# A change to a kernel

A Trainium2 kernel in Tile. Each change is traced through the code before it is run; then its result is given, and at the end why.

## The inputs

From the reference program:

~~~python
D_MODEL = 1024
BATCH = 1
SEQ = 1024
DEPTH = 2
MIX_WIDTH = D_MODEL
A_HEADS = 4
A_HEAD_DIM = MIX_WIDTH // 2 // A_HEADS
A_WIDTH = A_HEADS * A_HEAD_DIM
B_HEADS = 4
B_HEAD_DIM = MIX_WIDTH // 2 // B_HEADS
B_WIDTH = B_HEADS * B_HEAD_DIM
IN_AB = A_WIDTH + 2 * B_WIDTH
CONV_WIDTH = 31
POOL_WINDOWS = (2, 4, 8, 16)
C_GROUPS = len(POOL_WINDOWS)
C_GROUP_DIM = D_MODEL // C_GROUPS
D_FF = int(math.ceil((8 * D_MODEL / 3) / 256) * 256)
N_EVEN = (DEPTH + 1) // 2
N_ODD = DEPTH // 2
RMS_EPS = 1e-6
LN_EPS = 1e-5
kernel_name = "hybrid_fnet_conformer_poolformer_encoder"
_drawn_inputs = setup_inputs
def setup_inputs(seed: int = 0) -> dict:
    key = jax.random.key(seed)
    ks = jax.random.split(key, 20)
    f32 = jnp.float32
    nrm = lambda k, shape, fan_in: jax.random.normal(k, shape, f32) * (fan_in ** -0.5)
    gain = lambda k, shape: 1.0 + 0.05 * jax.random.normal(k, shape, f32)
    return {
        "x": jax.random.normal(ks[0], (BATCH, SEQ, D_MODEL), f32),
        "norm_mix_g": gain(ks[1], (DEPTH, D_MODEL)),
        "norm_ffn_g": gain(ks[2], (DEPTH, D_MODEL)),
        "w_in_ab": nrm(ks[3], (N_EVEN, D_MODEL, IN_AB), D_MODEL),
        "fnet_map": nrm(ks[4], (N_EVEN, A_HEADS, A_HEAD_DIM, A_HEAD_DIM), A_HEAD_DIM),
        "conv_w": nrm(ks[5], (N_EVEN, CONV_WIDTH, B_WIDTH), CONV_WIDTH),
        "conv_b": 0.02 * jax.random.normal(ks[6], (N_EVEN, B_WIDTH), f32),
        "conv_ln_g": gain(ks[7], (N_EVEN, B_WIDTH)),
        "conv_ln_b": 0.02 * jax.random.normal(ks[8], (N_EVEN, B_WIDTH), f32),
        "w_out_ab": nrm(ks[9], (N_EVEN, MIX_WIDTH, D_MODEL), MIX_WIDTH),
        "pool_map": nrm(ks[10], (N_ODD, C_GROUPS, C_GROUP_DIM, C_GROUP_DIM), C_GROUP_DIM),
        "pool_scale": 1.0 + 0.1 * jax.random.normal(ks[11], (N_ODD, D_MODEL), f32),
        "ffn_w_gate": nrm(ks[12], (DEPTH, D_MODEL, D_FF), D_MODEL),
        "ffn_w_up": nrm(ks[13], (DEPTH, D_MODEL, D_FF), D_MODEL),
        "ffn_w_down": nrm(ks[14], (DEPTH, D_FF, D_MODEL), D_FF),
        "final_g": gain(ks[15], (D_MODEL,)),
    }
def setup_inputs(seed=0):
    import zlib
    import numpy as np
    out = dict(_drawn_inputs(seed))
    spreads = {}
    factors = {'conv_b': 3.744, 'conv_ln_b': 7.314}
    for name, (base, spread) in spreads.items():
        noise = np.random.default_rng([zlib.crc32(name.encode()), seed]).standard_normal(out[name].shape)
        drawn = base * np.exp(spread * noise) if base else spread * noise
        out[name] = __import__('jax').numpy.asarray(drawn.astype(out[name].dtype))
    for name, factor in factors.items():
        out[name] = (out[name] * factor).astype(out[name].dtype)
    return out
~~~

## The kernel

This version passes the check below.

~~~python
import math
from contextlib import ExitStack
import numpy as np
import concourse.bass as bass
import concourse.tile as tile
from concourse import mybir
from concourse._compat import with_exitstack
F32 = mybir.dt.float32
F32R = mybir.dt.float32r
AF = mybir.ActivationFunctionType
ALU = mybir.AluOpType
PSUM = bass.MemoryType.PSUM
P = 128
S = 1024
D = 1024
KD = D // P
FF = 2816
NF = FF // P
TH = 512
TAPS = 31
PAD = TAPS // 2
UW = S + 2 * PAD
GROUPS = [4, 4, 4, 4, 4, 2]
WINDOWS = (2, 4, 8, 16)
RMS_EPS = 1e-6
LN_EPS = 1e-5
HALVES = (slice(0, TH), slice(TH, S))
V_MIX, V_FFN, V_FIN, V_CB, V_LG, V_LB, V_PS = 0, 16, 32, 40, 44, 48, 52
NV = 60
@with_exitstack
def trunk(ctx: ExitStack, tc: tile.TileContext, xT, vecs, cw, w_in, w_out, fmap, pmap,
          wg, wu, wd, cen_m, dft_h, dft_l, seq_h, seq_l, out):
    nc = tc.nc
    const = ctx.enter_context(tc.tile_pool(name="const", bufs=1))
    psum = ctx.enter_context(tc.tile_pool(name="psum", bufs=1, space=PSUM))
    arena = ctx.enter_context(tc.tile_pool(name="arena", bufs=1))
    def big(name, dt=F32, shape=(P, 1024)):
        return arena.tile(list(shape), dt, tag="big", name=name, bufs=30)
    def wide(name, cols=UW, dt=F32):
        return arena.tile([P, cols], dt, tag="wide", name=name, bufs=4)
    def half(name, dt=F32):
        return arena.tile([P, TH], dt, tag="half", name=name, bufs=14)
    def bank():
        return psum.tile([P, TH], F32, tag="ps", name="ps", bufs=6)
    TT = nc.vector.tensor_tensor
    STT = nc.vector.scalar_tensor_tensor
    vec = const.tile([P, NV], F32, name="vec")
    nc.scalar.dma_start(vec, vecs)
    cwt = const.tile([P, 4, TAPS], F32, name="cwt")
    nc.scalar.dma_start(cwt, cw)
    ones = const.tile([P, P], F32, name="ones")
    nc.vector.memset(ones, 1.0 / P)
    onesd = const.tile([P, P], F32, name="onesd")
    nc.vector.memset(onesd, 1.0 / D)
    cen = const.tile([P, P], F32, name="cen")
    nc.scalar.dma_start(cen, cen_m)
    eps = const.tile([P, 2], F32, name="eps")
    nc.vector.memset(eps[:, 0:1], RMS_EPS)
    nc.vector.memset(eps[:, 1:2], LN_EPS)
    gneg = const.tile([P, NV], F32, name="gneg")
    nc.vector.tensor_scalar(out=gneg, in0=vec, scalar1=-0.5, scalar2=None, op0=ALU.mult)
    def split(hi, lo, src, eng=None):
        nc.scalar.copy(hi, src)
        (eng or nc.vector).tensor_tensor(out=lo, in0=src, in1=hi.bitcast(F32), op=ALU.subtract)
    def mm3(ps, lhs, rhs, start, stop):
        (lh, ll), (rh, rl) = lhs, rhs
        nc.tensor.matmul(ps, lh, rh, start=start, stop=False)
        nc.tensor.matmul(ps, lh, rl, start=False, stop=False)
        nc.tensor.matmul(ps, ll, rh, start=False, stop=stop)
    def load_w(src, cols=1024, eng=None):
        raw = arena.tile([P, 1024], F32, tag="raw", name="raw", bufs=3)
        nc.sync.dma_start(raw[:, :cols], src)
        wh = arena.tile([P, 1024], F32R, tag="w", name="wh", bufs=6)
        wl = arena.tile([P, 1024], F32R, tag="w", name="wl", bufs=6)
        split(wh[:, :cols], wl[:, :cols], raw[:, :cols], eng)
        return wh, wl
    def wslice(w, i):
        return w[0][:, i * P:(i + 1) * P], w[1][:, i * P:(i + 1) * P]
    def rsqrt2(ps, e):
        y, v = half("y"), half("v")
        nc.scalar.activation(y, ps, AF.Abs_reciprocal_sqrt, bias=eps[:, e:e + 1])
        STT(out=v, in0=ps, scalar=(RMS_EPS, LN_EPS)[e], in1=y, op0=ALU.add, op1=ALU.mult)
        TT(out=v, in0=v, in1=y, op=ALU.mult)
        STT(out=v, in0=v, scalar=-3.0, in1=y, op0=ALU.add, op1=ALU.mult)
        return v
    def sq_acc(acc, src, first):
        if first:
            nc.scalar.activation(acc, src, AF.Square)
        else:
            sq = half("sq")
            nc.scalar.activation(sq, src, AF.Square)
            TT(out=acc, in0=acc, in1=sq, op=ALU.add)
    def inv_from(acc):
        ps = bank()
        nc.tensor.matmul(ps, onesd, acc, start=True, stop=True)
        return rsqrt2(ps, 0)
    def inv_rms(xs, t):
        acc = half("acc")
        for k in range(KD):
            sq_acc(acc, xs[k][:, HALVES[t]], k == 0)
        return inv_from(acc)
    gx_h = [big(f"gxh{k}", F32R) for k in range(KD)]
    gx_l = [big(f"gxl{k}", F32R) for k in range(KD)]
    def load_x(t):
        hs = HALVES[t]
        acc = half("acc")
        for k in range(KD):
            xin = half("xin")
            nc.sync.dma_start(xin, xT[k][:, hs])
            g = gneg[:, V_MIX + k:V_MIX + k + 1]
            nc.scalar.activation(gx_h[k][:, hs], xin, AF.Copy, scale=g)
            STT(out=gx_l[k][:, hs], in0=xin, scalar=g, in1=gx_h[k][:, hs].bitcast(F32),
                op0=ALU.mult, op1=ALU.subtract)
            sq_acc(acc, xin, k == 0)
        return inv_from(acc)
    def in_w(m):
        return load_w(w_in[m])
    def in_mm(w, t):
        ps = bank()
        for k in range(KD):
            mm3(ps, wslice(w, k), (gx_h[k][:, HALVES[t]], gx_l[k][:, HALVES[t]]), k == 0, k == KD - 1)
        return ps
    invs = [None, None]
    us = [wide(f"u{c}") for c in range(4)]
    for u in us:
        nc.gpsimd.memset(u[:, 0:PAD], 0.0)
        nc.gpsimd.memset(u[:, PAD + S:UW], 0.0)
    def vg(c, t, wv, wgt):
        pv, pg = in_mm(wv, t), in_mm(wgt, t)
        vt, g = half("vt"), half("g")
        TT(out=vt, in0=pv, in1=invs[t], op=ALU.mult)
        TT(out=g, in0=pg, in1=invs[t], op=ALU.mult)
        nc.scalar.activation(g, g, AF.Sigmoid)
        TT(out=us[c][:, PAD + t * TH:PAD + (t + 1) * TH], in0=vt, in1=g, op=ALU.mult)
    wv = in_w(4)
    invs[0] = load_x(0)
    wgt = in_w(8)
    vg(0, 0, wv, wgt)
    invs[1] = load_x(1)
    vg(0, 1, wv, wgt)
    for c in range(1, 4):
        w1 = in_w(4 + c), in_w(8 + c)
        for t in range(2):
            vg(c, t, *w1)
    df_hl = half("df_hl", F32R)
    df_h, df_l = df_hl[:, 0:2 * P], df_hl[:, 2 * P:4 * P]
    nc.gpsimd.dma_start(df_h, dft_h)
    nc.gpsimd.dma_start(df_l, dft_l)
    fm_h, fm_l = load_w(fmap, 512)
    tb_h = [big(f"tbh{i}", F32R, (P, 2, 4, P)) for i in range(2)]
    tb_l = [big(f"tbl{i}", F32R, (P, 2, 4, P)) for i in range(2)]
    for i in range(2):
        ps = bank()
        mm3(ps, (df_h[:, i * P:(i + 1) * P], df_l[:, i * P:(i + 1) * P]),
            (fm_h[:, :512], fm_l[:, :512]), True, True)
        psv = ps.rearrange("p (h e) -> p h e", h=4)
        for hh in range(2):
            pv = psv[:, 2 * hh:2 * hh + 2, :]
            nc.scalar.copy(tb_h[hh][:, :, i, :], pv)
            TT(out=tb_l[hh][:, :, i, :], in0=pv, in1=tb_h[hh][:, :, i, :].bitcast(F32), op=ALU.subtract)
    for dst in tb_h + tb_l:
        nc.vector.tensor_scalar(out=dst[:, :, 2:4, :], in0=dst[:, :, 0:2, :].bitcast(F32),
                                scalar1=-1.0, scalar2=None, op0=ALU.mult)
    sq_h, sq_l = [None] * 4, [None] * 4
    def load_seq(c):
        sq_h[c], sq_l[c] = big(f"sqh{c}", F32R), big(f"sql{c}", F32R)
        nc.gpsimd.dma_start(sq_h[c], seq_h[c])
        nc.gpsimd.dma_start(sq_l[c], seq_l[c])
    load_seq(0)
    load_seq(1)
    z_h, z_l = [], []
    for h in range(4):
        w = in_w(h)
        at = big("at")
        for t in range(2):
            TT(out=at[:, HALVES[t]], in0=in_mm(w, t), in1=invs[t], op=ALU.mult)
        zs = half("zs")
        z_h.append(big("zh", F32R))
        z_l.append(big("zl", F32R))
        q = [at[:, a * 256:(a + 1) * 256] for a in range(4)]
        z0, z1 = zs[:, 0:256], zs[:, 256:512]
        TT(out=z0, in0=q[0], in1=q[2], op=ALU.add)
        TT(out=z1, in0=q[1], in1=q[3], op=ALU.add)
        TT(out=q[0], in0=q[0], in1=q[2], op=ALU.subtract)
        TT(out=q[1], in0=q[1], in1=q[3], op=ALU.subtract)
        TT(out=q[2], in0=z0, in1=z1, op=ALU.add)
        TT(out=q[3], in0=z0, in1=z1, op=ALU.subtract)
        split(z_h[h], z_l[h], at)
    load_seq(2)
    load_seq(3)
    PLAN = ([(2, 1)], [(0, 1), (1, 2)], [(3, 1)], [(0, 1), (1, 0)])
    yb_h = [big(f"ybh{k}", F32R) for k in range(4)] + [None] * 4
    yb_l = [big(f"ybl{k}", F32R) for k in range(4)] + [None] * 4
    for cp in range(2):
        for h in range(4):
            yv_h = yb_h[h].rearrange("p (d c) -> p c d", c=4)
            yv_l = yb_l[h].rearrange("p (d c) -> p c d", c=4)
            wcs = []
            for c in (2 * cp, 2 * cp + 1):
                ps = bank()
                psv = ps.rearrange("p (j n) -> p j n", j=2)
                for j in range(2):
                    n = len(PLAN[c])
                    for i, (zi, tb) in enumerate(PLAN[c]):
                        o = zi * 256 + j * P
                        rhs = tuple(tt[h // 2][:, h % 2, tb:tb + 2, :].rearrange("p a e -> p (a e)")
                                    for tt in (tb_h, tb_l))
                        mm3(psv[:, j, :], (z_h[h][:, o:o + P], z_l[h][:, o:o + P]), rhs, i == 0, i == n - 1)
                wh, wl = half("wch", F32R), half("wcl", F32R)
                nc.scalar.copy(wh, ps)
                TT(out=wl, in0=ps, in1=wh.bitcast(F32), op=ALU.subtract)
                wcs.append((wh, wl))
            ps = bank()
            psv = ps.rearrange("p (c n) -> p c n", c=2)
            for ci, (wh, wl) in enumerate(wcs):
                c = 2 * cp + ci
                n = 0
                for j in range(2):
                    for r in range(2):
                        o = (j * 2 + r) * P
                        g = (r * 2 + j) * 256
                        mm3(psv[:, ci, :], (wh[:, o:o + P], wl[:, o:o + P]),
                            (sq_h[c][:, g:g + 256], sq_l[c][:, g:g + 256]), n == 0, n == 3)
                        n += 1
            nc.scalar.copy(yv_h[:, 2 * cp:2 * cp + 2, :], psv)
            TT(out=yv_l[:, 2 * cp:2 * cp + 2, :], in0=psv,
               in1=yv_h[:, 2 * cp:2 * cp + 2, :].bitcast(F32), op=ALU.subtract)
    xs = [big(f"x{k}") for k in range(KD)]
    for k in range(KD):
        nc.sync.dma_start(xs[k], xT[k])
    def op_one(hf, w, m, t):
        ks = range(4 * hf, 4 * hf + 4)
        ps = bank()
        for k in ks:
            mm3(ps, wslice(w, (k % 4) * 2 + m % 2),
                (yb_h[k][:, HALVES[t]], yb_l[k][:, HALVES[t]]), k == ks[0], k == ks[-1])
        TT(out=xs[m][:, HALVES[t]], in0=ps, in1=xs[m][:, HALVES[t]], op=ALU.add)
    for mp in range(4):
        w = load_w(w_out[mp])
        for m in (2 * mp, 2 * mp + 1):
            for t in range(2):
                op_one(0, w, m, t)
    def conv_dve(c):
        acc = psum.tile([P, S], F32, tag="acc", name="acc", bufs=1)
        cv = []
        for i in range(TAPS - 1):
            wv = cwt[:, c, i:i + 1]
            src = us[c][:, i:i + S]
            if i == 0:
                nc.vector.tensor_scalar(out=acc, in0=src, scalar1=wv,
                                        scalar2=vec[:, V_CB + c:V_CB + c + 1],
                                        op0=ALU.mult, op1=ALU.add)
            else:
                STT(out=acc, in0=src, scalar=wv, in1=acc, op0=ALU.mult, op1=ALU.add)
        for t in range(2):
            cv.append(half("cv"))
            o = TAPS - 1 + t * TH
            STT(out=cv[t], in0=us[c][:, o:o + TH], scalar=cwt[:, c, TAPS - 1:TAPS],
                in1=acc[:, HALVES[t]], op0=ALU.mult, op1=ALU.add)
        return cv
    def conv_pool(c):
        cv = []
        for t in range(2):
            a = half("cv")
            cv.append(a)
            for i in range(TAPS):
                wv = cwt[:, c, i:i + 1]
                src = us[c][:, i + t * TH:i + (t + 1) * TH]
                if i == 0:
                    nc.scalar.activation(a, src, AF.Identity, scale=wv, bias=vec[:, V_CB + c:V_CB + c + 1])
                else:
                    pr = arena.tile([P, TH], F32, tag="pr", name="pr", bufs=2)
                    nc.scalar.activation(pr, src, AF.Copy, scale=wv)
                    nc.gpsimd.tensor_tensor(out=a, in0=a, in1=pr, op=ALU.add)
        return cv
    def conv_ln(c, cv):
        yb_h[4 + c], yb_l[4 + c] = big(f"ybh{4 + c}", F32R), big(f"ybl{4 + c}", F32R)
        for t in range(2):
            hs = HALVES[t]
            ps = bank()
            nc.tensor.matmul(ps, cen, cv[t], start=True, stop=True)
            sq = half("sq")
            nc.scalar.activation(sq, ps, AF.Square)
            ps2 = bank()
            nc.tensor.matmul(ps2, ones, sq, start=True, stop=True)
            rs = rsqrt2(ps2, 1)
            TT(out=rs, in0=ps, in1=rs, op=ALU.mult)
            sv = half("sv")
            nc.scalar.activation(sv, rs, AF.Silu, bias=vec[:, V_LB + c:V_LB + c + 1],
                                 scale=gneg[:, V_LG + c:V_LG + c + 1])
            split(yb_h[4 + c][:, hs], yb_l[4 + c][:, hs], sv)
    cvs = [conv_pool(0)] + [None] * 3
    for c in range(1, 4):
        cvs[c] = conv_dve(c)
        conv_ln(c, cvs[c])
        if c == 1:
            conv_ln(0, cvs[0])
    for t in range(2):
        for mp in range(4):
            w = load_w(w_out[4 + mp])
            for m in (2 * mp, 2 * mp + 1):
                op_one(1, w, m, t)
    def ffn(layer):
        h_h = [big(f"hh{k}", F32R) for k in range(KD)]
        h_l = [big(f"hl{k}", F32R) for k in range(KD)]
        gcol = V_FFN + 8 * layer
        for t in range(2):
            inv = inv_rms(xs, t)
            for k in range(KD):
                hf = half("hf")
                STT(out=hf, in0=xs[k][:, HALVES[t]], scalar=gneg[:, gcol + k:gcol + k + 1],
                    in1=inv, op0=ALU.mult, op1=ALU.mult)
                split(h_h[k][:, HALVES[t]], h_l[k][:, HALVES[t]], hf)
        acts = {}
        def gate_up(f):
            g_w = load_w(wg[layer, f])
            u_w = load_w(wu[layer, f])
            alloc = wide if f % 4 == 0 else big
            a_h, a_l = alloc("ah", dt=F32R), alloc("al", dt=F32R)
            acts[f] = (a_h, a_l)
            for t in range(2):
                hs = HALVES[t]
                pg, pu = bank(), bank()
                for ps, w in ((pg, g_w), (pu, u_w)):
                    for k in range(KD):
                        mm3(ps, wslice(w, k), (h_h[k][:, hs], h_l[k][:, hs]), k == 0, k == KD - 1)
                s = half("s")
                nc.scalar.activation(s, pg, AF.Silu)
                TT(out=s, in0=pu, in1=s, op=ALU.mult)
                split(a_h[:, hs], a_l[:, hs], s)
        offs = [sum(GROUPS[:i]) for i in range(len(GROUPS))]
        def down(gi):
            gk = GROUPS[gi]
            base = offs[gi] * P * D
            def wload(mp):
                n = P * gk * 256
                src = wd[layer, base + mp * n:base + (mp + 1) * n].rearrange("(p q) -> p q", p=P)
                return load_w(src, gk * 256)
            def one(w, m, t):
                hs = HALVES[t]
                ps = bank()
                for i in range(gk):
                    a_h, a_l = acts[offs[gi] + i]
                    mm3(ps, wslice(w, i * 2 + m % 2), (a_h[:, hs], a_l[:, hs]), i == 0, i == gk - 1)
                TT(out=xs[m][:, hs], in0=ps, in1=xs[m][:, hs], op=ALU.add)
            if gi == len(GROUPS) - 1:
                for t in range(2):
                    for mp in range(4):
                        w = wload(mp)
                        for m in (2 * mp, 2 * mp + 1):
                            one(w, m, t)
            else:
                for mp in range(4):
                    w = wload(mp)
                    for m in (2 * mp, 2 * mp + 1):
                        for t in range(2):
                            one(w, m, t)
        ends = {offs[i] + GROUPS[i] - 1: i for i in range(len(GROUPS))}
        for f in range(NF):
            gate_up(f)
            if f - 1 in ends:
                down(ends[f - 1])
        down(len(GROUPS) - 1)
    ffn(0)
    invs = [inv_rms(xs, t) for t in range(2)]
    M = 8
    HW = S + 2 * M
    for g, w in enumerate(WINDOWS):
        pw = load_w(pmap[g], 512)
        pairs = []
        for kk in range(2):
            k = 2 * g + kk
            hp = wide("hp", HW)
            nc.gpsimd.memset(hp[:, 0:M], 0.0)
            nc.gpsimd.memset(hp[:, M + S:HW], 0.0)
            for t in range(2):
                STT(out=hp[:, M + t * TH:M + (t + 1) * TH], in0=xs[k][:, HALVES[t]],
                    scalar=gneg[:, V_MIX + 8 + k:V_MIX + 8 + k + 1], in1=invs[t],
                    op0=ALU.mult, op1=ALU.mult)
            cur, width, step = hp, HW, 1
            while step < w:
                nxt = wide("pw", HW)
                width -= step
                TT(out=nxt[:, 0:width], in0=cur[:, 0:width], in1=cur[:, step:step + width], op=ALU.add)
                cur, step = nxt, 2 * step
            off = M - w // 2
            d = big("pd")
            hv = hp[:, M:M + S]
            STT(out=d, in0=cur[:, off:off + S], scalar=1.0 / w, in1=hv, op0=ALU.mult, op1=ALU.subtract)
            for pos in list(range(w // 2)) + list(range(S - w // 2 + 1, S)):
                cnt = min(pos + w // 2, S) - max(pos - w // 2, 0)
                STT(out=d[:, pos:pos + 1], in0=cur[:, off + pos:off + pos + 1], scalar=1.0 / cnt,
                    in1=hv[:, pos:pos + 1], op0=ALU.mult, op1=ALU.subtract)
            dh, dl = big("dh", F32R), big("dl", F32R)
            split(dh, dl, d)
            pairs.append((dh, dl))
        for mi in range(2):
            m = 2 * g + mi
            for t in range(2):
                hs = HALVES[t]
                ps = bank()
                for kk in range(2):
                    mm3(ps, wslice(pw, kk * 2 + mi), (pairs[kk][0][:, hs], pairs[kk][1][:, hs]),
                        kk == 0, kk == 1)
                STT(out=xs[m][:, hs], in0=ps, scalar=vec[:, V_PS + m:V_PS + m + 1], in1=xs[m][:, hs],
                    op0=ALU.mult, op1=ALU.add)
    ffn(1)
    for t in range(2):
        hs = HALVES[t]
        inv = inv_rms(xs, t)
        for k in range(KD):
            o = half("o")
            STT(out=o, in0=xs[k][:, hs], scalar=gneg[:, V_FIN + k:V_FIN + k + 1], in1=inv,
                op0=ALU.mult, op1=ALU.mult)
            nc.sync.dma_start(out[k][:, hs], o)
def _round_f32r(a):
    b = np.ascontiguousarray(a, np.float32).view(np.uint32).astype(np.uint64)
    b = (b + 0x7FF + ((b >> 12) & 1)) & 0xFFFFF000
    return b.astype(np.uint32).view(np.float32)
def _pair(a):
    hi = _round_f32r(a.astype(np.float32))
    return hi, (a.astype(np.float32) - hi).astype(np.float32)
def _tables():
    i = np.arange(P)
    ang = 2.0 * np.pi * np.outer(i, i) / P
    norm = 1.0 / math.sqrt(S * P)
    dft = np.concatenate([np.sin(ang), np.cos(ang)], 1)
    b = np.arange(256)
    d = np.arange(256)
    blocks = []
    for c in range(4):
        th = 2.0 * np.pi * ((np.outer(b, 4 * d + c)) % S) / S
        for fn in (np.cos, np.sin):
            m = fn(th) * norm
            for j in range(2):
                blocks.append(m[j * P:(j + 1) * P])
    seq = np.concatenate(blocks, 1).reshape(P, 4, 1024).transpose(1, 0, 2)
    return _pair(dft) + _pair(seq)
def _cols(v):
    return np.ascontiguousarray(v.reshape(-1, P).T)
def kernel(**inputs):
    import concourse.bacc as _bacc
    from concourse.bass_utils import run_bass_kernel_spmd as _run
    f = {k: np.ascontiguousarray(v) for k, v in inputs.items()}
    a = {}
    a["xT"] = np.ascontiguousarray(f["x"][0].T).reshape(KD, P, S)
    a["vecs"] = np.concatenate(
        [_cols(f["norm_mix_g"]), _cols(f["norm_ffn_g"]), _cols(f["final_g"]), _cols(f["conv_b"]),
         _cols(f["conv_ln_g"]), _cols(f["conv_ln_b"]), _cols(f["pool_scale"])], 1)
    a["cw"] = np.ascontiguousarray(f["conv_w"][0].reshape(TAPS, 4, P).transpose(2, 1, 0))
    def tiles(w, mw):
        k, m = w.shape
        return np.ascontiguousarray(
            w.reshape(k // P, P, m // mw, mw).transpose(2, 1, 0, 3)).reshape(m // mw, P, k // P * mw)
    a["w_in"] = tiles(f["w_in_ab"][0], P)
    wo = f["w_out_ab"][0]
    a["w_out"] = np.concatenate([tiles(wo[:512], 256), tiles(wo[512:], 256)], 0)
    a["fmap"] = np.ascontiguousarray(f["fnet_map"][0].transpose(1, 0, 2)).reshape(P, 512)
    a["pmap"] = np.stack([tiles(f["pool_map"][0, g], 256)[0] for g in range(4)])
    a["wg"] = np.stack([tiles(f["ffn_w_gate"][l], P) for l in range(2)])
    a["wu"] = np.stack([tiles(f["ffn_w_up"][l], P) for l in range(2)])
    wd = []
    for l in range(2):
        parts, o = [], 0
        for g in GROUPS:
            parts.append(tiles(f["ffn_w_down"][l, o * P:(o + g) * P], 256).reshape(-1))
            o += g
        wd.append(np.concatenate(parts))
    a["wd"] = np.stack(wd)
    a["cen"] = (np.eye(P) - 1.0 / P).astype(np.float32)
    a["dft_h"], a["dft_l"], a["seq_h"], a["seq_l"] = _tables()
    nc = _bacc.Bacc("TRN2", target_bir_lowering=False, num_devices=1)
    arrays, args = {}, []
    for name, v in a.items():
        v = np.ascontiguousarray(v)
        arrays[f"in_{name}"] = v
        args.append(nc.dram_tensor(f"in_{name}", v.shape, mybir.dt.from_np(v.dtype), kind="ExternalInput").ap())
    args.append(nc.dram_tensor("out_0", (KD, P, S), F32, kind="ExternalOutput").ap())
    with tile.TileContext(nc) as tc:
        trunk(tc, *args)
    r = _run(nc, [arrays], core_ids=[0])
    got = np.asarray(r.results[0]["out_0"]).reshape(D, S)
    return np.ascontiguousarray(got.T).reshape(1, S, D)
~~~

## The check

Each version is built for the chip and then run in the instruction-level simulator with its race detector on. The run must end, and the outputs must be finite and agree with the reference within bounds. A version can fail by a data race, a semaphore race, a deadlock, NaN or inf, wrong values, a read of memory that it has not written, or a refusal by the build. The simulator fills memory that was never written with NaN and refuses most reads of bytes that still belong to an earlier tile. Tile gives a tile its slot at its first write; tiles of one tag take their slots in the order in which the code first writes them, while other ready work may be reordered; a deadlock over slots is found when the kernel is built. The race detector takes semaphore waits and drains, with what follows from them, as order. Queue order serves between TensorE's matmuls and transposes, except in the row-tile case below; on another engine it does not order a compute instruction's write after an earlier compute instruction's read, whatever the distance. It also counts as data races, when nothing orders them, two engines on one PSUM bank and 32-partition quadrant, reads included; two matmuls from different row tiles of one tiling mode into one bank and quadrant; and two Pool instructions in which different Q7 cores both read or both write the same 16 partitions, the cores being counted from each operand's start partition. A wait on an engine's compute instruction covers its earlier compute instructions. Most reads of SBUF or PSUM bytes last written under another tensor's name are refused, padding included.

## Change 1, to the kernel above

~~~diff
--- before.py
+++ after.py
@@ -39,21 +39,23 @@
     def wide(name, cols=UW, dt=F32):
         return arena.tile([P, cols], dt, tag="wide", name=name, bufs=4)
     def half(name, dt=F32):
-        return arena.tile([P, TH], dt, tag="half", name=name, bufs=14)
-    def bank():
-        return psum.tile([P, TH], F32, tag="ps", name="ps", bufs=6)
+        return arena.tile([P, TH], dt, tag="half", name=name, bufs=8)
+    def small(name, dt=F32):
+        return arena.tile([P, TH], dt, tag="ln", name=name, bufs=4)
+    def bank(tag="ps"):
+        return psum.tile([P, TH], F32, tag=tag, name=tag, bufs=4 if tag == "ps" else 2)
     TT = nc.vector.tensor_tensor
     STT = nc.vector.scalar_tensor_tensor
     vec = const.tile([P, NV], F32, name="vec")
-    nc.scalar.dma_start(vec, vecs)
+    nc.gpsimd.dma_start(vec, vecs)
     cwt = const.tile([P, 4, TAPS], F32, name="cwt")
-    nc.scalar.dma_start(cwt, cw)
+    nc.gpsimd.dma_start(cwt, cw)
     ones = const.tile([P, P], F32, name="ones")
     nc.vector.memset(ones, 1.0 / P)
     onesd = const.tile([P, P], F32, name="onesd")
     nc.vector.memset(onesd, 1.0 / D)
     cen = const.tile([P, P], F32, name="cen")
-    nc.scalar.dma_start(cen, cen_m)
+    nc.gpsimd.dma_start(cen, cen_m)
     eps = const.tile([P, 2], F32, name="eps")
     nc.vector.memset(eps[:, 0:1], RMS_EPS)
     nc.vector.memset(eps[:, 1:2], LN_EPS)
@@ -67,17 +69,17 @@
         nc.tensor.matmul(ps, lh, rh, start=start, stop=False)
         nc.tensor.matmul(ps, lh, rl, start=False, stop=False)
         nc.tensor.matmul(ps, ll, rh, start=False, stop=stop)
-    def load_w(src, cols=1024, eng=None):
-        raw = arena.tile([P, 1024], F32, tag="raw", name="raw", bufs=3)
-        nc.sync.dma_start(raw[:, :cols], src)
+    def load_w(src, cols=1024, eng=None, q=nc.sync):
+        raw = arena.tile([P, 1024], F32, tag="raw", name="raw", bufs=2)
+        q.dma_start(raw[:, :cols], src)
         wh = arena.tile([P, 1024], F32R, tag="w", name="wh", bufs=6)
         wl = arena.tile([P, 1024], F32R, tag="w", name="wl", bufs=6)
         split(wh[:, :cols], wl[:, :cols], raw[:, :cols], eng)
         return wh, wl
     def wslice(w, i):
         return w[0][:, i * P:(i + 1) * P], w[1][:, i * P:(i + 1) * P]
-    def rsqrt2(ps, e):
-        y, v = half("y"), half("v")
+    def rsqrt2(ps, e, alloc):
+        y, v = alloc("y"), alloc("v")
         nc.scalar.activation(y, ps, AF.Abs_reciprocal_sqrt, bias=eps[:, e:e + 1])
         STT(out=v, in0=ps, scalar=(RMS_EPS, LN_EPS)[e], in1=y, op0=ALU.add, op1=ALU.mult)
         TT(out=v, in0=v, in1=y, op=ALU.mult)
@@ -91,9 +93,9 @@
             nc.scalar.activation(sq, src, AF.Square)
             TT(out=acc, in0=acc, in1=sq, op=ALU.add)
     def inv_from(acc):
-        ps = bank()
+        ps = bank("lnp")
         nc.tensor.matmul(ps, onesd, acc, start=True, stop=True)
-        return rsqrt2(ps, 0)
+        return rsqrt2(ps, 0, half)
     def inv_rms(xs, t):
         acc = half("acc")
         for k in range(KD):
@@ -101,20 +103,25 @@
         return inv_from(acc)
     gx_h = [big(f"gxh{k}", F32R) for k in range(KD)]
     gx_l = [big(f"gxl{k}", F32R) for k in range(KD)]
-    def load_x(t):
+    xin = [big(f"xin{k}") for k in range(KD)]
+    def load_x(t, eng):
+        for k in range(KD):
+            eng.dma_start(xin[k][:, HALVES[t]], xT[k][:, HALVES[t]])
+        return [xin[k][:, HALVES[t]] for k in range(KD)]
+    def split_x(t, xin):
         hs = HALVES[t]
+        for k in range(KD):
+            g = gneg[:, V_MIX + k:V_MIX + k + 1]
+            nc.scalar.activation(gx_h[k][:, hs], xin[k], AF.Copy, scale=g)
+            STT(out=gx_l[k][:, hs], in0=xin[k], scalar=g, in1=gx_h[k][:, hs].bitcast(F32),
+                op0=ALU.mult, op1=ALU.subtract)
+    def acc_x(xin):
         acc = half("acc")
         for k in range(KD):
-            xin = half("xin")
-            nc.sync.dma_start(xin, xT[k][:, hs])
-            g = gneg[:, V_MIX + k:V_MIX + k + 1]
-            nc.scalar.activation(gx_h[k][:, hs], xin, AF.Copy, scale=g)
-            STT(out=gx_l[k][:, hs], in0=xin, scalar=g, in1=gx_h[k][:, hs].bitcast(F32),
-                op0=ALU.mult, op1=ALU.subtract)
-            sq_acc(acc, xin, k == 0)
-        return inv_from(acc)
-    def in_w(m):
-        return load_w(w_in[m])
+            sq_acc(acc, xin[k], k == 0)
+        return acc
+    def in_w(m, q=nc.sync):
+        return load_w(w_in[m], q=q)
     def in_mm(w, t):
         ps = bank()
         for k in range(KD):
@@ -126,18 +133,29 @@
         nc.gpsimd.memset(u[:, 0:PAD], 0.0)
         nc.gpsimd.memset(u[:, PAD + S:UW], 0.0)
     def vg(c, t, wv, wgt):
-        pv, pg = in_mm(wv, t), in_mm(wgt, t)
+        vg_evac(c, t, in_mm(wv, t), in_mm(wgt, t))
+    def vg_evac(c, t, pv, pg):
         vt, g = half("vt"), half("g")
         TT(out=vt, in0=pv, in1=invs[t], op=ALU.mult)
         TT(out=g, in0=pg, in1=invs[t], op=ALU.mult)
         nc.scalar.activation(g, g, AF.Sigmoid)
         TT(out=us[c][:, PAD + t * TH:PAD + (t + 1) * TH], in0=vt, in1=g, op=ALU.mult)
-    wv = in_w(4)
-    invs[0] = load_x(0)
-    wgt = in_w(8)
-    vg(0, 0, wv, wgt)
-    invs[1] = load_x(1)
-    vg(0, 1, wv, wgt)
+    xin0 = load_x(0, nc.sync)
+    wv = in_w(4, nc.scalar)
+    split_x(0, xin0)
+    pv = [in_mm(wv, 0)]
+    wgt = in_w(8, nc.scalar)
+    xin1 = load_x(1, nc.sync)
+    pg = [in_mm(wgt, 0)]
+    acc = acc_x(xin0)
+    split_x(1, xin1)
+    invs[0] = inv_from(acc)
+    pv.append(in_mm(wv, 1))
+    acc = acc_x(xin1)
+    pg.append(in_mm(wgt, 1))
+    invs[1] = inv_from(acc)
+    for t in range(2):
+        vg_evac(0, t, pv[t], pg[t])
     for c in range(1, 4):
         w1 = in_w(4 + c), in_w(8 + c)
         for t in range(2):
@@ -253,7 +271,7 @@
             else:
                 STT(out=acc, in0=src, scalar=wv, in1=acc, op0=ALU.mult, op1=ALU.add)
         for t in range(2):
-            cv.append(half("cv"))
+            cv.append(arena.tile([P, TH], F32, tag="cv", name="cv", bufs=4))
             o = TAPS - 1 + t * TH
             STT(out=cv[t], in0=us[c][:, o:o + TH], scalar=cwt[:, c, TAPS - 1:TAPS],
                 in1=acc[:, HALVES[t]], op0=ALU.mult, op1=ALU.add)
@@ -261,7 +279,7 @@
     def conv_pool(c):
         cv = []
         for t in range(2):
-            a = half("cv")
+            a = arena.tile([P, TH], F32, tag="cv", name="cv", bufs=4)
             cv.append(a)
             for i in range(TAPS):
                 wv = cwt[:, c, i:i + 1]
@@ -277,15 +295,15 @@
         yb_h[4 + c], yb_l[4 + c] = big(f"ybh{4 + c}", F32R), big(f"ybl{4 + c}", F32R)
         for t in range(2):
             hs = HALVES[t]
-            ps = bank()
+            ps = bank("lnp")
             nc.tensor.matmul(ps, cen, cv[t], start=True, stop=True)
-            sq = half("sq")
+            sq = small("sq")
             nc.scalar.activation(sq, ps, AF.Square)
-            ps2 = bank()
+            ps2 = bank("lnp")
             nc.tensor.matmul(ps2, ones, sq, start=True, stop=True)
-            rs = rsqrt2(ps2, 1)
+            rs = rsqrt2(ps2, 1, small)
             TT(out=rs, in0=ps, in1=rs, op=ALU.mult)
-            sv = half("sv")
+            sv = small("sv")
             nc.scalar.activation(sv, rs, AF.Silu, bias=vec[:, V_LB + c:V_LB + c + 1],
                                  scale=gneg[:, V_LG + c:V_LG + c + 1])
             split(yb_h[4 + c][:, hs], yb_l[4 + c][:, hs], sv)
~~~

### Trace

1. Hunks in order.
 - `half` goes from 14 to 8 slots. New `small` has tag "ln", 4 slots of 2048 B. `bank(tag)` gives "ps" 4 banks and any other tag 2.
 - `vec`, `cwt` and `cen` load from the Pool queue instead of ACT.
 - `load_w`: "raw" goes from 3 to 2 slots, with queue argument `q`.
 - `rsqrt2` takes `alloc`; `inv_from` uses bank "lnp" and `half`.
 - `xin` becomes eight "big" tiles; `load_x`, `split_x` and `acc_x` are separated; `in_w` takes a queue.
 - `vg_evac` is split from `vg`, and the prologue is reordered so that four banks stay open.
 - Convolution outputs go to tag "cv", 4 slots. `conv_ln` uses "lnp" and "ln".

2. Does SBUF still fit? Bytes per partition after the change:
 - big 30×4096 = 122880
 - wide 4×4224 = 16896 (4216 padded)
 - half 8×2048 = 16384
 - ln 8192, cv 8192, raw 8192
 - w 6×4096 = 24576
 - pr 4096

 The arena sums to 209408. Constants are vec 256, cwt 512, three matrices 1536, eps 32 and gneg 256, or 2592 in all. The total is 212000. The Trainium skill's SBUF page leaves about 208 KiB usable, which is 212992. The earlier version had half 28672 and raw 12288 where this has 16384+8192+8192+8192; both are 40960, so the total is unchanged.

3. PSUM: ps 4 banks, lnp 2, and `acc` of [P, 1024] F32, which is 4096 B or 2 banks. The sum is 8, exactly the bank count.

4. Are names and bindings sound? `q=nc.sync` is evaluated when `load_w` is defined, after `nc = tc.nc`. The inner `load_x` reads the outer `xin`, which is never rebound; `split_x` and `acc_x` shadow it with a parameter. `vg_evac` reads `invs[t]` when called, after both entries are set. The later list `q = [at[...]...]` is a trunk local and cannot change the `load_w` parameter. The outer `acc` and `pv` are consumed before they are rebound. All three `rsqrt2` arguments are given at both calls.

5. Who writes `xin` before its reads? `eng.dma_start(xin[k][:, HALVES[t]], ...)` fills columns 0:512 for t=0 and 512:1024 for t=1. `split_x(0, xin0)` and `acc_x(xin0)` read only 0:512, and the t=1 calls read only 512:1024. Every byte read was written under that name. The second DMA touches columns disjoint from those being read for half 0, and Tile places the semaphores.

6. Data in the prologue: `gx_h[k][:, hs]` and `gx_l` for t=0 come from `split_x(0, xin0)`, before `in_mm(wv, 0)`. `split_x(1, xin1)` precedes `in_mm(wv, 1)`. `gneg` depends on the Pool DMA of `vec`, a tracked read. F32 to F32 needs no cast, so Pool, SP and ACT queues are all legal for these loads.

7. Can the four open "ps" banks deadlock? First writes run pv0, pg0, pv1, pg1: slots 1 to 4. Their release needs `invs[0]` and `invs[1]`, whose matmuls use "lnp". No fifth "ps" bank is needed before `vg_evac(0, 0, ...)`, which frees slots 1 and 2. c=1's first `in_mm` takes one of those. No cycle.

8. Weights in the prologue: w4 and w8 use 4 of 6 "w" slots and both "raw" slots. w5's `raw` waits for w4's split, which needs only its own wh and wl. w5 takes the last two "w" slots; w9 waits for w4's last matmul, `in_mm(wv, 1)`. That needs gx half 1, pv1's bank and nothing of w9.

9. "big" slots at the start: xin 8, gx 16, total 24. tb adds 4, making 28, and sqh0 and sql0 make 30. sqh1 must wait for an `xin` release. The readers of xin0 are `activation(... AF.Copy)`, the STT and the Square; none depends on the sequence tables or on Pool work after `vec`. All eight `xin` therefore leave, and live tiles become gx 16 + tb 4 + sq 4 = 24.

10. The head loop is tighter. h=0 and h=1 leave four z tiles: 28. at2 is 29, zh2 is 30, and zl2 is number 31. Is that a deadlock? A gx slot frees once the h=3 matmuls end. These need w3 and two "ps" banks, no "big" tile. With h=2 evacuated into at2, both its banks are free, so four are available. The w slots hold w1, w2 and w3 at most, and raw needs one slot. Nothing ready is blocked by zl2, and other ready work may be scheduled ahead of it, so h=3's matmuls run and free 16 slots. The drop from 6 to 4 banks does not bind here, since two are enough.

11. "half" with 8 slots. Prologue: one acc, transient sq, y and v; invs[0] and invs[1] persist, then vt and g. Live at most acc, sq, invs and a few temporaries. With df_hl and zs added the count still stays below 8. In the Fourier stage each h makes wch and wcl for two c: 4 live, 8 for two heads in flight. A fifth pair would wait on matmuls whose inputs already exist, provided sq_h is loaded; load_seq(2) and load_seq(3) take freed gx slots. FFN: inv, y, acc, sq and hf are transients, with two persistent `invs` in the pooling phase. There is no cycle.

12. "cv": conv_pool(0) writes two, conv_dve(1) two: 4 slots full. conv_dve(2) needs the slots of cv1, released by `matmul(ps, cen, cv[t])` in conv_ln(1), which the code emits before it. If Pool is slow, cv0 keeps two slots and cvs[2] still uses cv1's two. cvs[3] takes slots freed by conv_ln(0) or conv_ln(2). The chain only points backwards.

13. "lnp" and "ln" in conv_ln: ps sits in one bank until `TT(out=rs, in0=ps, in1=rs)`, ps2 in the other until the first STT. The next t's ps takes ps2's bank, and its ps2 waits for the old ps, whose last reader needs nothing newer. "ln" order is sq, y, v, sv: four live at most; the next sq takes the first one's slot after the `ones` matmul. conv_ln(0) waits on Pool but its predecessors are complete, so it delays rather than locks.

14. Races: engines on one PSUM bank go matmul, ACT, DVE through true dependences. `acc` is two banks used by DVE alone. The changed `cv` tiles of `conv_pool` are written by ACT then Pool at equal partitions, with dependences on `a`. The new DVE operands keep at most one PSUM input each, and all start at partition 0, so the quadrant hang cannot arise.

15. Arithmetic: `acc_x` squares the same halves in the same order, the product with `invs` is unchanged, and sign handling by `gneg` is unchanged.

16. Weighing: no fault was met. The riskiest new use is the eight `xin` tiles within the 30 "big" slots. It closes because `acc_x` and `split_x` are their only readers and precede the tables. The forecast is that this version builds, runs to the end and agrees with the reference.

Verdict before the run: it passes the check (chance of passing: 90 in 100).

### Result

The version passed the check.

## Why change 1 passed

A near version deadlocked:

~~~text
DeadlockException: Deadlock detected!
Tile xin_188 (needed by I-189, InstDMACopy from kernel.py::108) is waiting for a slot of tag 'half' of pool 'arena' (bufs=14); all of that tag's slots are held by xin_107, xin_109, xin_111, xin_113, xin_115, xin_117, xin_119, xin_121, xin_176, xin_178, xin_180, xin_182, xin_184, xin_186.
Tile wh_365 (needed by I-367, InstTensorCopy from kernel.py::63) is waiting for a slot of tag 'w' of pool 'arena' (bufs=6); all of that tag's slots are held by wh_125, wh_172, wh_359, wl_126, wl_173, wl_360.
[cut]
~~~

From that version to this one (the hunks that bear on the fault; 7 others are left out):

~~~diff
--- before.py
+++ after.py
@@ -40,7 +40,9 @@
         return arena.tile([P, cols], dt, tag="wide", name=name, bufs=4)
     def half(name, dt=F32):
-        return arena.tile([P, TH], dt, tag="half", name=name, bufs=14)
-    def bank():
-        return psum.tile([P, TH], F32, tag="ps", name="ps", bufs=6)
+        return arena.tile([P, TH], dt, tag="half", name=name, bufs=8)
+    def small(name, dt=F32):
+        return arena.tile([P, TH], dt, tag="ln", name=name, bufs=4)
+    def bank(tag="ps"):
+        return psum.tile([P, TH], F32, tag=tag, name=tag, bufs=4 if tag == "ps" else 2)
     TT = nc.vector.tensor_tensor
     STT = nc.vector.scalar_tensor_tensor
@@ -102,10 +104,9 @@
     gx_h = [big(f"gxh{k}", F32R) for k in range(KD)]
     gx_l = [big(f"gxl{k}", F32R) for k in range(KD)]
+    xin = [big(f"xin{k}") for k in range(KD)]
     def load_x(t, eng):
-        xin = []
         for k in range(KD):
-            xin.append(half("xin"))
-            eng.dma_start(xin[k], xT[k][:, HALVES[t]])
-        return xin
+            eng.dma_start(xin[k][:, HALVES[t]], xT[k][:, HALVES[t]])
+        return [xin[k][:, HALVES[t]] for k in range(KD)]
     def split_x(t, xin):
         hs = HALVES[t]
~~~

The version passes. The prologue keeps half 0 of x live across the load of half 1: `acc_x(xin0)`, its last reader, comes after `load_x(1, nc.sync)`.

In the near version each half was `half("xin")`. Eight tiles of t=0 and six of t=1 filled the 14 slots; xin_188, the seventh of t=1, waited. No t=0 tile could be released before its Square in `acc_x`. That needs `acc = half("acc")`, also tag "half" and first written after all eight t=1 loads. So xin_188 waited for tiles whose release waited behind xin_188. The message lists exactly those 8 + 6 holders. The wait of wh_365 on tag "w" likely follows: the first weights, likely wh_125 and wl_126, are still needed by `in_mm(wv, 1)`, which needs half 1.

Here `xin = [big(f"xin{k}") for k in range(KD)]` makes eight full-width tiles written once per half. They and the 16 gx tiles take 24 of 30 "big" slots, so the t=1 loads need no new slot. `acc` then takes one of the 8 "half" slots with no xin tile ahead of it.

The deciding rule, stated with the check: tiles of one tag get slots at first write, in code order. Whether eight "half" slots would suffice without the "cv" and "ln" tags is not run.

On a chip. No chip run of this version is shown, and a pass in the simulator leaves that open.

The trace in hindsight. The forecast was right. Step 9 decided it: 8 xin plus 16 gx are 24 of 30 "big" slots, and no reader of xin waits on a later "big" tile. Step 14 says too much with "through true dependences": in the unchanged loop that fills `tb_h` and `tb_l`, the ACT copy for `hh` = 1 and the DVE subtraction for `hh` = 0 read one bank with no data dependence between them, and it is Tile's same-bank ordering that keeps them apart. Recounted: 209408 + 2592 = 212000 bytes, and 4 + 2 + 2 = 8 banks. The trace never stated that `acc` comes after `load_x(1, nc.sync)` in first-write order and must not be queued behind a load that waits for it, so its closing reason is incomplete. Step 11 rested on a loose count of "half" ("a few temporaries"). The pass settles the slot doubts of steps 7 to 13 for the build.

To carry over. When loads are hoisted ahead of the reduction that releases the earlier loads, list the first writes per tag in code order and check that the reduction's own accumulator is not queued behind a load that waits for it.
